# Stick-breaking attention schedule: order of the per-item PE products and of the matmuls that accumulate into the score banks

A Trainium2 kernel in raw Bass, reviewed for correctness before it was run.

## The reference

~~~python
import jax, jax.numpy as jnp
from jax import lax
import numpy as np
D_MODEL = 1024
BATCH = 1
SEQ = 512
DEPTH = 1
CHUNK = 64
SG_BLOCK = 128
A_WIDTH = 1024
A_GROUPS = 8
A_GROUP_DIM = A_WIDTH // A_GROUPS
B_WIDTH = 1024
B_GROUPS = 8
CONV_WIDTH = 3
D_FF = 4 * D_MODEL
N_BRANCHES = 2
EPS = 1e-6
IN_COLS = 2 * A_WIDTH + 3 * B_WIDTH + N_BRANCHES * D_MODEL
def rmsnorm(x, g):
    xf = x.astype(jnp.float32)
    y = xf * lax.rsqrt(jnp.mean(xf * xf, axis=-1, keepdims=True) + EPS)
    return (y * g.astype(jnp.float32)).astype(x.dtype)
def chunk_mask():
    c = jnp.arange(SG_BLOCK) // CHUNK
    return c[None, :] <= c[:, None]
def spatial_gating(u, v, w_s, b_s):
    bsz, s, _ = v.shape
    vb = v.reshape(bsz, s // SG_BLOCK, SG_BLOCK, A_GROUPS, A_GROUP_DIM)
    w = jnp.where(chunk_mask()[None], w_s, jnp.zeros_like(w_s))
    mixed = jnp.einsum('gij,bnjgc->bnigc', w, vb) + b_s.T[None, None, :, :, None]
    return u * mixed.reshape(bsz, s, A_WIDTH)
def causal_dwconv(z, w):
    s = z.shape[1]
    zp = jnp.pad(z, ((0, 0), (CONV_WIDTH - 1, 0), (0, 0)))
    y = w[0] * zp[:, 0:s]
    for k in range(1, CONV_WIDTH):
        y = y + w[k] * zp[:, k:k + s]
    return y
def first_inputs(seed: int = 0) -> dict:
    key = jax.random.key(seed)
    ks = jax.random.split(key, 16)
    f32 = jnp.float32
    nrm = lambda k, shape, scale: jax.random.normal(k, shape, f32) * scale
    return {
        "x": nrm(ks[0], (BATCH, SEQ, D_MODEL), 1.0),
        "norm_mix_g": 1.0 + nrm(ks[1], (DEPTH, D_MODEL), 0.1),
        "w_in": nrm(ks[2], (DEPTH, D_MODEL, IN_COLS), D_MODEL ** -0.5),
        "b_gate": nrm(ks[3], (DEPTH, N_BRANCHES * D_MODEL), 0.01),
        "norm_v_g": 1.0 + nrm(ks[4], (DEPTH, A_WIDTH), 0.1),
        "w_s": nrm(ks[5], (DEPTH, A_GROUPS, SG_BLOCK, SG_BLOCK), SG_BLOCK ** -0.5),
        "b_s": 1.0 + nrm(ks[6], (DEPTH, A_GROUPS, SG_BLOCK), 0.1),
        "conv_w": nrm(ks[7], (DEPTH, CONV_WIDTH, B_WIDTH), CONV_WIDTH ** -0.5),
        "w_proj_a": nrm(ks[8], (DEPTH, A_WIDTH, D_MODEL), A_WIDTH ** -0.5),
        "w_proj_b": nrm(ks[9], (DEPTH, B_WIDTH, D_MODEL), B_WIDTH ** -0.5),
        "w_out": nrm(ks[10], (DEPTH, D_MODEL, D_MODEL), D_MODEL ** -0.5),
        "norm_ff_g": 1.0 + nrm(ks[11], (DEPTH, D_MODEL), 0.1),
        "w_ff1": nrm(ks[12], (DEPTH, D_MODEL, D_FF), D_MODEL ** -0.5),
        "w_ff2": nrm(ks[13], (DEPTH, D_FF, D_MODEL), D_FF ** -0.5),
        "norm_final_g": 1.0 + nrm(ks[14], (D_MODEL,), 0.1),
    }
def first_block(x, norm_mix_g, w_in, b_gate, norm_v_g, w_s, b_s, conv_w, w_proj_a, w_proj_b,
              w_out, norm_ff_g, w_ff1, w_ff2, norm_final_g):
    split_at = [A_WIDTH, 2 * A_WIDTH, 2 * A_WIDTH + B_WIDTH, 2 * A_WIDTH + 2 * B_WIDTH,
                2 * A_WIDTH + 3 * B_WIDTH, 2 * A_WIDTH + 3 * B_WIDTH + D_MODEL]
    for l in range(DEPTH):
        h = rmsnorm(x, norm_mix_g[l])
        proj = jnp.einsum('bsd,dc->bsc', h, w_in[l])
        u, v, bg, cg, xs, ga, gb = jnp.split(proj, split_at, axis=-1)
        ga = ga + b_gate[l, :D_MODEL]
        gb = gb + b_gate[l, D_MODEL:]
        u = jax.nn.gelu(u, approximate=False)
        v = rmsnorm(jax.nn.gelu(v, approximate=False), norm_v_g[l])
        a = spatial_gating(u, v, w_s[l], b_s[l])
        c = bg * causal_dwconv(cg * xs, conv_w[l])
        m = (jax.nn.sigmoid(ga) * jnp.einsum('bsc,cd->bsd', a, w_proj_a[l])
             + jax.nn.sigmoid(gb) * jnp.einsum('bsc,cd->bsd', c, w_proj_b[l]))
        x = x + jnp.einsum('bsd,de->bse', m, w_out[l])
        hf = rmsnorm(x, norm_ff_g[l])
        z = jax.nn.relu(jnp.einsum('bsd,df->bsf', hf, w_ff1[l]))
        x = x + jnp.einsum('bsf,fd->bsd', z * z, w_ff2[l])
    return rmsnorm(x, norm_final_g)
Q_BLOCK = 128
SB_HEAD_DIM = 64
SB_HEADS = (D_MODEL // 2) // SB_HEAD_DIM
SB_WIDTH = SB_HEADS * SB_HEAD_DIM
GLA_HEADS = 4
GLA_DV = (D_MODEL // 2) // GLA_HEADS
GLA_DK = GLA_DV // 2
GLA_VWIDTH = GLA_HEADS * GLA_DV
GLA_KWIDTH = GLA_HEADS * GLA_DK
GLA_GATE_RANK = 16
GLA_TAU = 16.0
MIX_WIDTH = SB_WIDTH + GLA_VWIDTH
D_FF_2 = 2816
N_MOD = 6
IN_SPLITS = (SB_WIDTH, SB_WIDTH, SB_WIDTH,
             GLA_KWIDTH, GLA_KWIDTH, GLA_VWIDTH,
             GLA_VWIDTH, GLA_GATE_RANK)
IN_WIDTH = sum(IN_SPLITS)
def rms_norm(x, gain):
    xf = x.astype(jnp.float32)
    n = xf * lax.rsqrt(jnp.mean(xf * xf, axis=-1, keepdims=True) + EPS)
    return (n * gain.astype(jnp.float32)).astype(x.dtype)
def modulate(h, shift, scale):
    return h * (1 + scale[:, None, :]) + shift[:, None, :]
def stick_breaking_attention(q, k, v):
    B, S, H, d = q.shape
    q = q.transpose(0, 2, 1, 3)
    k = k.transpose(0, 2, 1, 3)
    v = v.transpose(0, 2, 1, 3)
    scale = d ** -0.5
    outs = []
    for i in range(S // Q_BLOCK):
        start = i * Q_BLOCK
        end = start + Q_BLOCK
        qb = q[:, :, start:end]
        kb = k[:, :, :end]
        vb = v[:, :, :end]
        z = jnp.einsum('bhqd,bhkd->bhqk', qb, kb).astype(jnp.float32) * scale
        t_pos = start + jnp.arange(Q_BLOCK)
        s_pos = jnp.arange(end)
        mask = s_pos[None, :] < t_pos[:, None]
        log_one_minus = jnp.where(mask, jax.nn.log_sigmoid(-z), 0.0)
        shifted = jnp.concatenate(
            [log_one_minus[..., 1:], jnp.zeros_like(log_one_minus[..., :1])], axis=-1)
        between = lax.cumsum(shifted, axis=3, reverse=True)
        weights = jnp.where(mask, jnp.exp(jax.nn.log_sigmoid(z) + between), 0.0)
        outs.append(jnp.einsum('bhqk,bhkd->bhqd', weights.astype(vb.dtype), vb))
    o = jnp.concatenate(outs, axis=2)
    return o.transpose(0, 2, 1, 3).reshape(B, S, H * d)
def gla_chunk_causal(q, k, v, log_alpha):
    B, S, H, dk = q.shape
    dv = v.shape[-1]
    nc = S // CHUNK
    qc = q.reshape(B, nc, CHUNK, H, dk).astype(jnp.float32) * (dk ** -0.5)
    kc = k.reshape(B, nc, CHUNK, H, dk).astype(jnp.float32)
    vc = v.reshape(B, nc, CHUNK, H, dv).astype(jnp.float32)
    la = log_alpha.reshape(B, nc, CHUNK, H, dk).astype(jnp.float32)
    cum = jnp.cumsum(la, axis=2)
    total = cum[:, :, -1]
    k_dec = kc * jnp.exp(total[:, :, None] - cum)
    chunk_kv = jnp.einsum('bnchk,bnchv->nbhkv', k_dec, vc)
    chunk_decay = jnp.exp(total).transpose(1, 0, 2, 3)
    def step(state, inp):
        decay, kv = inp
        state = decay[..., None] * state + kv
        return state, state
    s0 = jnp.zeros((B, H, dk, dv), jnp.float32)
    _, states = lax.scan(step, s0, (chunk_decay, chunk_kv))
    o = jnp.einsum('bnchk,nbhkv->bnchv', qc, states)
    return o.reshape(B, S, H * dv)
def causal_depthwise_conv(u, w, b):
    S = u.shape[1]
    up = jnp.pad(u, ((0, 0), (CONV_WIDTH - 1, 0), (0, 0)))
    out = b
    for j in range(CONV_WIDTH):
        out = out + w[j] * up[:, j:j + S]
    return out
def second_inputs(seed: int = 0) -> dict:
    key = jax.random.key(seed)
    ks = jax.random.split(key, 18)
    def nrm(k, shape, scale):
        return jax.random.normal(k, shape, jnp.float32) * scale
    L, D = DEPTH, D_MODEL
    return {
        "x": nrm(ks[0], (BATCH, SEQ, D), 1.0),
        "c": nrm(ks[1], (BATCH, D), 1.0),
        "w_ada": nrm(ks[2], (L, D, N_MOD * D), 0.5 * D ** -0.5),
        "b_ada": nrm(ks[3], (L, N_MOD * D), 0.01),
        "g_norm1": 1.0 + nrm(ks[4], (L, D), 0.02),
        "w_in": nrm(ks[5], (L, D, IN_WIDTH), D ** -0.5),
        "w_fg2": nrm(ks[6], (L, GLA_GATE_RANK, GLA_KWIDTH), GLA_GATE_RANK ** -0.5),
        "b_fg2": nrm(ks[7], (L, GLA_KWIDTH), 0.1),
        "g_gla_out": 1.0 + nrm(ks[8], (L, GLA_VWIDTH), 0.02),
        "w_out": nrm(ks[9], (L, MIX_WIDTH, D), MIX_WIDTH ** -0.5),
        "g_norm2": 1.0 + nrm(ks[10], (L, D), 0.02),
        "w_up": nrm(ks[11], (L, D, 2 * D_FF_2), D ** -0.5),
        "w_conv": nrm(ks[12], (L, CONV_WIDTH, 2 * D_FF_2), CONV_WIDTH ** -0.5),
        "b_conv": nrm(ks[13], (L, 2 * D_FF_2), 0.01),
        "w_down": nrm(ks[14], (L, D_FF_2, D), D_FF_2 ** -0.5),
        "g_final": 1.0 + nrm(ks[15], (D,), 0.02),
    }
def second_block(x, c, w_ada, b_ada, g_norm1, w_in, w_fg2, b_fg2, g_gla_out, w_out,
              g_norm2, w_up, w_conv, b_conv, w_down, g_final):
    B, S, _ = x.shape
    offsets = np.cumsum(IN_SPLITS)[:-1].tolist()
    for l in range(DEPTH):
        mod = jax.nn.silu(c) @ w_ada[l] + b_ada[l]
        shift1, scale1, gate1, shift2, scale2, gate2 = jnp.split(mod, N_MOD, axis=-1)
        h = modulate(rms_norm(x, g_norm1[l]), shift1, scale1)
        proj = h @ w_in[l]
        sb_q, sb_k, sb_v, gq, gk, gv, gg, gf = jnp.split(proj, offsets, axis=-1)
        o_sb = stick_breaking_attention(
            sb_q.reshape(B, S, SB_HEADS, SB_HEAD_DIM),
            sb_k.reshape(B, S, SB_HEADS, SB_HEAD_DIM),
            sb_v.reshape(B, S, SB_HEADS, SB_HEAD_DIM))
        log_alpha = jax.nn.log_sigmoid(
            (gf @ w_fg2[l] + b_fg2[l]).astype(jnp.float32)) / GLA_TAU
        o_gla = gla_chunk_causal(
            gq.reshape(B, S, GLA_HEADS, GLA_DK),
            gk.reshape(B, S, GLA_HEADS, GLA_DK),
            gv.reshape(B, S, GLA_HEADS, GLA_DV),
            log_alpha.reshape(B, S, GLA_HEADS, GLA_DK))
        oh = o_gla.reshape(B, S, GLA_HEADS, GLA_DV)
        oh = oh * lax.rsqrt(jnp.mean(oh * oh, axis=-1, keepdims=True) + EPS)
        o_gla = (oh.reshape(B, S, GLA_VWIDTH) * g_gla_out[l].astype(jnp.float32)
                 ).astype(x.dtype) * jax.nn.silu(gg)
        mixed = jnp.concatenate([o_sb.astype(x.dtype), o_gla], axis=-1) @ w_out[l]
        x = x + (1 + gate1[:, None, :]) * mixed
        h2 = modulate(rms_norm(x, g_norm2[l]), shift2, scale2)
        u = causal_depthwise_conv(h2 @ w_up[l], w_conv[l], b_conv[l])
        val, gte = jnp.split(u, 2, axis=-1)
        x = x + (1 + gate2[:, None, :]) * ((val * jax.nn.silu(gte)) @ w_down[l])
    return rms_norm(x, g_final)
def setup_inputs(seed=0):
    out = dict(first_inputs(seed))
    for name, value in second_inputs(seed + 1).items():
        if name != "x":
            out[name + "_2"] = value
    return out
def reference(
    x, norm_mix_g, w_in, b_gate, norm_v_g, w_s, b_s, conv_w, w_proj_a, w_proj_b, w_out,
    norm_ff_g, w_ff1, w_ff2, norm_final_g, c_2, w_ada_2, b_ada_2, g_norm1_2, w_in_2, w_fg2_2,
    b_fg2_2, g_gla_out_2, w_out_2, g_norm2_2, w_up_2, w_conv_2, b_conv_2, w_down_2, g_final_2,
):
    x = first_block(
        x, norm_mix_g, w_in, b_gate, norm_v_g, w_s, b_s, conv_w, w_proj_a, w_proj_b, w_out,
        norm_ff_g, w_ff1, w_ff2, norm_final_g,
    )
    return second_block(
        x, c_2, w_ada_2, b_ada_2, g_norm1_2, w_in_2, w_fg2_2, b_fg2_2, g_gla_out_2, w_out_2,
        g_norm2_2, w_up_2, w_conv_2, b_conv_2, w_down_2, g_final_2,
    )
_drawn_inputs = setup_inputs
def setup_inputs(seed=0):
    import zlib
    import numpy as np
    out = dict(_drawn_inputs(seed))
    spreads = {}
    factors = {'b_gate': 8.0,
     'g_norm1_2': 2.686,
     'g_gla_out_2': 6.492,
     'g_norm2_2': 3.897,
     'b_conv_2': 8.0,
     'g_final_2': 2.878}
    for name, (base, spread) in spreads.items():
        noise = np.random.default_rng([zlib.crc32(name.encode()), seed]).standard_normal(out[name].shape)
        drawn = base * np.exp(spread * noise) if base else spread * noise
        out[name] = __import__('jax').numpy.asarray(drawn.astype(out[name].dtype))
    for name, factor in factors.items():
        out[name] = (out[name] * factor).astype(out[name].dtype)
    return out
~~~

## The kernel before

This version passed the check below.

Parts that the change does not touch are left out, as marked.

~~~python
from contextlib import ExitStack
import concourse.bass as bass
from concourse import mybir
P = 128
S = 512
D = 1024
KT = D // P
HALF = KT // 2
HALF_S = S // 2
UNIT = 256
NBLK = S // P
EPS = 1e-6
F2 = 2816
SB_HEADS, SB_DIM = 8, 64
GLA_HEADS, DK, DV, CHUNK = 4, 64, 128, 64
NCH = S // CHUNK
RANK = 16
TAU = 16.0
NMOD = 6
F32 = mybir.dt.float32
F32R = mybir.dt.float32r
BF16 = mybir.dt.bfloat16
ALU = mybir.AluOpType
ACT = mybir.ActivationFunctionType
QUADS = [("v", 2), ("u", 2), ("ga", 2), ("pa", 2), ("cg", 2), ("xs", 2), ("bg", 2), ("gb", 2), ("pb", 2),
         ("out", 2), ("ff", 16), ("w2", 6), ("out2", 2), ("mlp", 12), ("last_up", 3), ("last_down", 1)]
FIRST = {}
for _name, _n in QUADS:
    FIRST[_name] = sum(n for _, n in QUADS[:len(FIRST)])
NQ = sum(n for _, n in QUADS)
OPERANDS = [("x0", 8), ("n1", 8), ("u", 8), ("bg", 8), ("pb", 8), ("n2", 8), ("ff", 32), ("n3", 8), ("gla", 4),
            ("n4", 16), ("mlp", 16), ("last", 6)]
MADE = {}
for _name, _n in OPERANDS:
    MADE[_name] = sum(n for _, n in OPERANDS[:len(MADE)])
VALUES = [(name, n) for name, n in OPERANDS if name not in ("x0", "bg", "n2")]
VALUED = {}
for _name, _n in VALUES:
    VALUED[_name] = sum(n for _, n in VALUES[:len(VALUED)])
C_NMIX, C_BGATE, C_NV, C_CONV, C_NFF, C_C, C_NFIN = 0, 8, 24, 32, 56, 64, 72
C_BADA, C_G1, C_BFG, C_GGLA, C_G2, C_GFIN = 128, 176, 184, 186, 190, 198
C_WCONV, C_BCONV = 256, 388
F2T = 2 * F2 // P
LAST_K = (F2 - 2 * D) // P
DOWN = [(0, 1), (1, 1), (0, 0), (1, 0), (2, 0), (2, 1), (3, 0), (3, 1)]
DOWN_STEP = {part: n for n, part in enumerate(DOWN)}
ADA = 3 * P
ADA_NOW = 10
ADA_LATE = [range(30, 37), range(37, 39), range(39, 48)]
HEADS_AT_ONCE = 2
PARTS = 4
ITEMS = [[(2, 0), (3, 2 * P)], [(1, 0)], [(0, 0)]]
N_ITEMS = len(ITEMS) * SB_HEADS // HEADS_AT_ONCE
TILE_KINDS = [("v", 4), ("q", 2), ("k", 2), ("gk", 2), ("gv", 4), ("q", 2), ("k", 2), ("gq", 2), ("gg", 4)]
MIX_TILES = []
for _name, _n in TILE_KINDS:
    _seen = sum(kind == _name for kind, _ in MIX_TILES)
    MIX_TILES += [(_name, _seen + m) for m in range(_n)]
MIX_TILE = {kind: t for t, kind in enumerate(MIX_TILES)}
Z_BOUND = 40.0
VALUE_WEIGHTS = {4: (0,), 5: (1, 2), 6: (3,), 7: ()}
BEHIND_TILE = {0: (4,), 1: (), 2: (), 3: (5, 6), 4: (7,), 5: (8, 9)}
def mixer_schedule():
    attend = {(8, 0): 0, (9, 1): 1, (10, 2): 2, (11, 3): 3, (13, 1): 4, (14, 3): 5, (17, 0): 6, (17, 3): 7, (18, 3): 8,
              (19, 3): 9, (20, 3): 10, (21, 3): 11, (22, 3): 12, (23, 3): 13}
    others = {(9, 0): [("k_dec", 0)], (9, 3): [("turn_k", 0)], (10, 0): [("k_dec", 1)], (10, 3): [("turn_k", 1)],
              (11, 1): [("turn_gv", 0)], (12, 1): [("turn_gv", 1)], (13, 1): [("turn_gv", 2)], (14, 1): [("turn_gv", 3)],
              (15, 0): [("kv", 0)], (15, 2): [("kv", 1)], (16, 0): [("kv", 2)], (16, 2): [("kv", 3)],
              (23, 1): [("gated", 0), ("gated", 1)]}
    behind = {}
    for n in range(4):
        for part, kind in ((0, "o"), (3, "turn_o")):
            at = (23, 3) if (kind, n) == ("turn_o", 3) else (19 + n, part)
            others[at] = [(kind, n)] + others.get(at, [])
        behind[(19 + n, 0)] = [("ms", n)]
        behind[(19 + n, 1)] = [("unit", n)]
    order = [("tile", 0)]
    for t in range(1, 4):
        order += [("tile", t)]
    order += [("part", (4, 0, 6)), ("part", (4, 6, KT)), ("fg", 0), ("tile", 5), ("fg", 1), ("tile", 6), ("fg", 2), ("decayed", 0),
              ("tile", 7)]
    shaped, split = [], []
    for t in range(8, 24):
        for part in range(PARTS):
            order.append(("part", (t, part * KT // PARTS, (part + 1) * KT // PARTS)))
            order += others.get((t, part), [])
            if split:
                order.append(("lo", split.pop()))
            if shaped:
                split.append(shaped.pop())
                order.append(("sp", split[0]))
            order += behind.get((t, part), [])
            if (t, part) == (22, 1):
                order.append(("silu", 0))
            step = attend.get((t, part))
            if step is not None:
                if step < N_ITEMS:
                    order.append(("z", step))
                    shaped.append(step)
                if step == 0:
                    order.append(("decayed", 1))
                if 1 <= step <= N_ITEMS:
                    order.append(("tri", step - 1))
                if step >= 2:
                    order.append(("pv", step - 2))
    order += [("silu", 1), ("gated", 2), ("gated", 3)]
    return order
MIXER = mixer_schedule()
def vector_order():
    def ends_tile(event):
        return event[0] == "tile" or (event[0] == "part" and event[1][2] == KT)
    order, held, late = [], None, []
    for event in MIXER:
        if event[0] in ("tile", "part"):
            if held is not None:
                order += [held] + late
            held, late = None, []
            if ends_tile(event):
                held = event
        elif held is None or event[0] in ("turn_k", "turn_gv", "turn_o", "z", "lo") or event in (("fg", 1), ("fg", 2)):
            order.append(event)
        else:
            late.append(event)
    return order + ([held] if held is not None else []) + late
VECTOR_MIXER = vector_order()
AUX2 = {e: n for n, e in enumerate(e for e in MIXER if e[0] in ("fg", "turn_k", "turn_gv", "kv", "o", "turn_o"))}
def item(m):
    pair, kind = m // len(ITEMS), m % len(ITEMS)
    blocks = [(i, P * i, S - P * i, c0) for i, c0 in ITEMS[kind]]
    return pair, kind, blocks, sum(width for _, _, width, _ in blocks)
def build(nc, a, out):
    ctx = ExitStack()
    with ctx:
        def sb(name, cols, dt=F32, parts=P):
            return ctx.enter_context(nc.sbuf_tensor(name, [parts, cols], dt))
        def sem(name):
            return ctx.enter_context(nc.semaphore(name))
        scratch = ExitStack()
        under_hi0 = scratch.enter_context(nc.sbuf_tensor("under_hi0", [P, KT * S], F32))
        under_lo0 = scratch.enter_context(nc.sbuf_tensor("under_lo0", [P, KT * S], F32))
        scores_r = scratch.enter_context(nc.sbuf_tensor("scores_low", [P, 6 * S], F32R))
        yb_r = scratch.enter_context(nc.sbuf_tensor("scores_high", [P, 4 * S], F32R))
        kept_r = scratch.enter_context(nc.sbuf_tensor("down_weights_hi", [P, KT * S], F32R))
        mixw = scratch.enter_context(nc.sbuf_tensor("mix_weights", [P, 8 * P], F32))
        scratch.enter_context(nc.sbuf_tensor("under_weights_hi", [P, 4 * KT * P], F32))
        mixb = scratch.enter_context(nc.sbuf_tensor("mix_bias", [P, 8 * P], F32))
        scratch.close()
        hi0 = sb("operand_hi0", KT * S, F32R)
        lo0 = sb("operand_lo0", KT * S, F32R)
        shared = sb("ada_or_attention", 6 * S)
        yb = sb("conv_or_gate", 4 * S)
        kept = sb("kept", KT * S)
        w_hi_five = sb("weights_hi", 5 * KT * P, F32R)
        w_lo_five = sb("weights_lo", 5 * KT * P, F32R)
        w_hi_all, w_lo_all, value_hi, value_lo = (
            w[:, first * KT * P:(first + 4) * KT * P] for first in (1, 0) for w in (w_hi_five, w_lo_five))
        w_hi, w_lo = ([w[:, k * KT * P:(k + 1) * KT * P] for k in range(4)] for w in (w_hi_all, w_lo_all))
        hi1 = sb("operand_hi1", KT * S, F32R)
        lo1 = sb("operand_lo1", KT * S, F32R)
        OP = [(hi0, lo0), (hi1, lo1)]
        raw = [sb(f"raw{j}", KT * UNIT) for j in range(2)]
        x = sb("x_features", KT * S)
        gates = sb("gates", KT * S)
        table = sb("vector_table", 512)
        mod = sb("modulation", NMOD * KT)
# ... lines 166 to 180 left out
        gain2 = sb("gain_of_two_norms", KT)
        neg_one = sb("minus_ones", P, F32R)
        neg_tri = sb("minus_lower_triangle", P, F32R)
        before = sb("key_before_query", P)
        epsc = sb("eps", 1)
        def banks(name, n):
            return ctx.enter_context(nc.psum_tensor(name, [P, n * S], F32))[:, :]
# ... lines 188 to 191 left out
        Z = [two_aux, two_banks]
# ... lines 193 to 200 left out
        E = [shared[:, 2 * j * S:2 * (j + 1) * S] for j in range(3)]
        E_lo = [scores_r[:, 2 * j * S:2 * (j + 1) * S] for j in range(3)]
        E_hi = [yb_r[:, 2 * j * S:2 * (j + 1) * S] for j in range(2)]
        later = [None, ssum[:, :], under_lo0[:, 6 * S:6 * S + 6 * P]]
        GG = [gates[:, n * S:(n + 1) * S] for n in (0, 1, 4, 5)]
        GG_PAIRS = [gates[:, c * S:(c + 2) * S] for c in (0, 4)]
# ... lines 207 to 219 left out
        X_BANKS = [aux[3], ps[3], ps[2], aux[2]]
# ... lines 221 to 225 left out
        gate_dram = nc.dram_tensor("gate_by_feature", (1, D), F32, kind="Internal").ap()
# ... lines 227 to 259 left out
        reset_ready, gate_done = sem("reset_ready"), sem("gate_done")
        z_done, z_low, z_exp, z_log, sp_raw, sp_done, sp_hi, sp_lo, tri_done, w_exp, w_masked, pv_done, later_done = (
            sem(n) for n in ("z_done", "z_low", "z_exp", "z_log", "sp_raw", "sp_done", "sp_hi", "sp_lo", "tri_done", "w_exp",
                             "w_masked", "pv_done", "later_done"))
        attn_hi, attn_lo = sem("attn_hi"), sem("attn_lo")
        rows_landed, gate_written = sem("rows_landed"), sem("gate_written")
# ... lines 266 to 273 left out
        F = FIRST
        MIX_Q = F["w2"]
        mixer_columns = [2 * S, 2 * S + UNIT, 0, S, 3 * S + UNIT, 4 * S, 4 * S + UNIT, UNIT, S + UNIT, 3 * S,
                         5 * S, 5 * S + UNIT]
        def gate_columns(part):
            return hi0[:, 0:KT * 2 * RANK].rearrange("p (k e n) -> p k e n", e=2, n=RANK)[:, :, part, :]
        def heads(buf, c0, width):
            return buf.rearrange("p (e n) -> p e n", e=HEADS_AT_ONCE)[:, :, c0:c0 + width]
        def diagonals(buf, kind):
            if kind == 0:
                return buf.rearrange("p (e b n) -> p e b n", e=HEADS_AT_ONCE, n=2 * P)[:, :, :, 0:P]
            return heads(buf, 0, P)
        def x_free(d):
# ... lines 287 to 290 left out
        NORM = {name: n for n, name in enumerate(["n1", "n2", "n3", "between", "n4", "n4 late"])}
        SUM = {name: n for n, name in enumerate(["n2", "between", "n4"])}
# ... lines 293 to 302 left out
        @block.sync
        def _(sp):
            xt = a["x"][0].rearrange("(b p) n -> p b n", p=P)
            def load_x(c):
                cs = slice(c * 2 * P, (c + 1) * 2 * P)
                sp.dma_start(gates[:, :].rearrange("p (b n) -> p b n", b=NBLK)[:, :, cs], xt[:, :, cs])\
                  .then_inc(x_loaded[c], 16)
            def unit(q, j, w, row_tile, column, k_tiles=KT):
                if not (isinstance(q, int) and q == 0):
                    sp.wait_ge(w_lo_done, 4 * (q - 1) + 2 * j + 2)
                sp.dma_start(raw[j][:, 0:k_tiles * UNIT].rearrange("p (k n) -> p k n", n=UNIT),
                             rows(w)[:, bass.ds(row_tile, k_tiles), bass.ds(column, UNIT)])\
                  .then_inc(raw_landed[j], 16)
            def columns(q0, w, c0, n=2):
                with sp.Fori(0, n) as i:
                    for j in range(2):
                        unit(q0 + i, j, w, 0, c0 + 2 * UNIT * i + UNIT * j)
            w_in = a["w_in"][0]
            for half, landed in enumerate((first_landed, raw_landed[0])):
                load_x(half)
                ks = slice(half * HALF, (half + 1) * HALF)
                sp.dma_start(raw[0][:, :].rearrange("p (k n) -> p k n", n=UNIT)[:, ks, :],
                             rows(w_in)[:, ks, D:D + UNIT]).then_inc(landed, 16)
            for c in range(2, 4):
# ... lines 327 to 338 left out
            columns(F["out"], a["w_out"][0], 0)
            with sp.Fori(0, 4) as c:
                for part in range(2):
                    with sp.Fori(0, 2) as i:
                        q = F["ff"] + 4 * c + 2 * part + i
                        for j in range(2):
# ... lines 345 to 351 left out
            w_up, w_down = a["w_up_2"][0], a["w_down_2"][0]
            with sp.Fori(0, 2) as c:
                with sp.Fori(0, 4) as i:
                    for j in range(2):
                        unit(F["mlp"] + 6 * c + i, j, w_up, 0, D * c + UNIT * i + F2 * j)
                with sp.Fori(0, 2) as i:
                    for j in range(2):
                        unit(F["mlp"] + 6 * c + 4 + i, j, w_down, KT * c, 2 * UNIT * i + UNIT * j)
            sp.dma_start(down_raw.rearrange("p (k n) -> p k n", n=S), rows(w_down)[:, 2 * KT:2 * KT + LAST_K, S:2 * S])\
              .then_inc(down_landed, 16)
            for i in range(3):
# ... lines 363 to 366 left out
            for b in range(NBLK):
                sp.wait_ge(dve_scaled, 2 * b + 2 if b < 3 else 7)
                if b < 3:
                    sp.dma_start(out_rows[b], gates[:, b * D:(b + 1) * D]).then_inc(out_written, 16)
                else:
                    sp.dma_start(out_rows[b][:, S:D], gates[:, b * D + S:(b + 1) * D]).then_inc(out_written, 16)
            sp.wait_ge(out_written, 5 * 16)
        @block.gpsimd
        def _(pool):
            pool.memset(ident[:, :], 0.0).then_inc(masks_begun, 1)
            pool.memset(neg_tri[:, :].bitcast(F32), -1.0).then_inc(masks_begun, 1)
            pool.memset(before[:, :], 1.0).then_inc(masks_begun, 1)
            pool.wait_ge(masks_begun, 3)
            pool.affine_select(out=ident[:, :], in_=ident[:, :], compare_op=ALU.not_equal, fill=1.0, base=0,
                               pattern=[[-1, P]], channel_multiplier=1).then_inc(consts, 1)
            pool.affine_select(out=neg_tri[:, :], in_=neg_tri[:, :].bitcast(F32), compare_op=ALU.is_ge, fill=0.0, base=0,
                               pattern=[[-1, P]], channel_multiplier=1).then_inc(consts, 1)
            pool.affine_select(out=before[:, :], in_=before[:, :], compare_op=ALU.is_gt, fill=0.0, base=0,
# ... lines 385 to 387 left out
            pool.memset(eps_sq, EPS * EPS).then_inc(consts, 1)
            pool.memset(neg_one[:, :].bitcast(F32), -1.0).then_inc(consts, 1)
            pool.memset(epsc[:, :], EPS).then_inc(consts, 1)
            pool.wait_ge(x_loaded[3], 16)
# ... lines 392 to 414 left out
            pool.dma_start(gate_row[:, :], gate_dram[0].partition_broadcast(P)).then_inc(rows_landed, 16)
            def gate_weights(buf, width, c0, signal):
                w = buf[:, 0:LAST_K * width].rearrange("p (k n) -> p k n", n=width)
                pool.tensor_tensor(w, w, gate_row[:, c0:c0 + width].unsqueeze(1).to_broadcast([P, LAST_K, width]),
                                   ALU.mult).then_inc(signal, 1)
            pool.wait_ge(rows_landed, 2 * 16)
# ... lines 421 to 426 left out
        def _(pe):
# ... lines 428 to 437 left out
            def products(q, tiles, op, ready, first, last, k_tiles=KT, bank=None, slot=None):
                a_hi, a_lo = OP[op]
                for kt in range(first, last):
# ... lines 441 to 443 left out
                    for k in tiles:
                        wh, wl = (w[k if slot is None else slot][:, kt * P:(kt + 1) * P] for w in (w_hi, w_lo))
                        dst = ps[k] if bank is None else bank
                        pe.matmul(dst[:, :], wh, ah, start=(kt == 0), stop=False)
                        pe.matmul(dst[:, :], wh, al, start=False, stop=False)
                        mm = pe.matmul(dst[:, :], wl, ah, start=False, stop=(kt == k_tiles - 1))
                        if kt == k_tiles - 1:
                            mm.then_inc(tile_done, 1)
# ... lines 452 to 482 left out
            def sum_squares(norm):
# ... lines 484 to 495 left out
                for b in range(NBLK):
                    pe.matmul(aux[0][:, b:b + 1], sums[:, b * P:(b + 1) * P], mean_w, start=(b == 0), stop=False,
                              skip_group_check=True)
                if norm == "n3":
                    pe.wait_ge(ada_step, 1 + KT * (NMOD * KT // 3))
# ... lines 501 to 504 left out
                for b in range(NBLK):
                    mm = pe.matmul(aux[0][:, b:b + 1], last[:, b * P:(b + 1) * P], mean_w, start=False,
                                   stop=(b == NBLK - 1), skip_group_check=True)
                mm.then_inc(norm_summed, 1)
            def spread_rms(norm, bank=1):
# ... lines 510 to 644 left out
            def low_rank():
                pe.wait_ge(gf_lo, 1)
                for kt in range(KT):
                    c0 = kt * 2 * RANK
                    pe.matmul(aux[2][0:2 * RANK, :], hi0[:, c0:c0 + 2 * RANK], hi1[:, kt * S:(kt + 1) * S],
                              start=(kt == 0), stop=(kt == KT - 1), skip_group_check=True)
                    mm = pe.matmul(aux[2][0:RANK, :], hi0[:, c0:c0 + RANK], lo1[:, kt * S:(kt + 1) * S],
                                   start=False, stop=(kt == KT - 1), skip_group_check=True)
                return mm
            def chunk_products(r):
# ... lines 655 to 663 left out
            def read_states(r):
                pair, first = r // 2, r % 2 * NCH // 2
                for m in range(NCH // 2):
                    c = first + m
                    st = (pair * NCH + c) * DV
                    for e in range(2):
                        part = slice(e * DK, (e + 1) * DK)
                        mm = pe.matmul(aux[2][part, m * DV:(m + 1) * DV], gq[pair][part, c * CHUNK:(c + 1) * CHUNK],
                                       states[part, st:st + DV], start=(m == 0), stop=True, skip_group_check=True)
                return mm
            def mixer_tile(t, first=0, last=KT):
                stream(MIX_Q + t // 4, (t % 4,), 1, first=first, last=last, free=mix_slot(MIX_TILES[t - 2]), bank=ps[t % 2],
                       slot=3 if t == 4 else None)
            def value_blocks(blocks, ready=None):
                for kt in range(KT):
# ... lines 679 to 681 left out
                    for b in blocks:
                        ah, al = (op[:, kt * S + b * P:kt * S + (b + 1) * P] for op in OP[1])
                        dst = ps[b % 2].rearrange("p (t n) -> p t n", n=P)
                        pe.matmul(dst, ah, wh, start=(kt == 0), stop=False)
                        pe.matmul(dst, al, wh, start=False, stop=False)
                        mm = pe.matmul(dst, ah, wl, start=False, stop=(kt == KT - 1))
                        if kt == KT - 1:
                            mm.then_inc(tile_done, 1)
            for event in MIXER:
                kind, n = event
                if kind == "tile":
                    if n == 0:
                        for k in range(4):
                            pe.wait_ge(w_lo_done, 4 * MIX_Q + k + 1)
                            pe.wait_ge(bank_read[k], MIX_Q)
                        value_blocks((0, 1), made(MADE["n3"]))
                    elif 1 < n < 4:
                        pe.wait_ge(*mix_slot(("v", n - 2)))
                        value_blocks((n,))
                    elif n >= 4:
                        mixer_tile(n)
                    if n == 1:
                        sum_squares("between")
                    if n == 2:
                        pe.wait_ge(mod_done, 7)
                        spread_rms("between", 3)
                elif kind == "part":
                    mixer_tile(*n)
                elif kind == "turn_gv":
                    pe.wait_ge(*mix_slot(("gv", n)))
                    fill(event, lambda: turn_into_aux2(tb(n % 2)))
                elif kind == "fg" and n == 0:
                    fill(event, low_rank)
                elif kind == "fg":
                    if n == 1:
                        pe.wait_ge(small_loaded, 64)
                    fill(event, lambda: pe.matmul(aux[2][:, :], wfg[:, (n - 1) * P:n * P], gf_t, start=True, stop=True))
                elif kind == "turn_k":
                    pe.wait_ge(k_dec, n + 1)
                    fill(event, lambda: turn_into_aux2(gate_y[n]))
                elif kind == "kv":
                    fill(event, lambda: chunk_products(n))
                elif kind == "o":
                    pe.wait_ge(g_state, (NCH - 1) * (n // 2 + 1))
                    pe.wait_ge(*mix_slot(("gq", n // 2)))
                    fill(event, lambda: read_states(n))
                elif kind == "turn_o":
                    fill(event, lambda: turn_into_aux2(tb(n % 2)))
                elif kind == "z":
                    pair, which, blocks, width = item(n)
                    if which == 0:
                        pe.wait_ge(*mix_slot(("k", pair)))
                    if n >= 2:
                        pe.wait_ge(w_exp, n - 1)
                    q_t, k_t = tile(gates, pair), tile(gates, 4 + pair)
                    for i, t0, cols, c0 in blocks:
                        for e in range(HEADS_AT_ONCE):
                            part = slice(e * SB_DIM, (e + 1) * SB_DIM)
                            mm = pe.matmul(Z[n % 2][:, e * S + c0:e * S + c0 + cols], k_t[part, t0:t0 + P], q_t[part, t0:S],
                                           start=(c0 == 0), stop=True, skip_group_check=True)
                    mm.then_inc(z_done, 1)
                elif kind == "tri":
                    pair, which, blocks, width = item(n)
                    halves, zb = (E_hi[n % 2], E_lo[n % 3]), Z[n % 2]
                    pe.wait_ge(sp_lo, n + 1)
                    for e in range(HEADS_AT_ONCE):
                        for sp in halves:
                            pe.matmul(zb[:, e * S:e * S + width], neg_tri[:, :], sp[:, e * S:e * S + width],
                                      start=False, stop=True, skip_group_check=True)
                    if which > 0:
                        pe.wait_ge(later_done, 4 * pair + 2 * which)
                    for e in range(HEADS_AT_ONCE):
                        if which == 0:
                            for sp in halves:
                                mm = pe.matmul(zb[:, e * S + P:e * S + 2 * P], neg_one[:, :],
                                               sp[:, e * S + 2 * P:e * S + 3 * P], start=False, stop=True,
                                               skip_group_check=True)
                        else:
                            cols = (which + 1) * P
                            mm = pe.matmul(zb[:, e * S + P:e * S + P + cols], neg_one[:, :].bitcast(F32),
                                           later[which][:, e * cols:(e + 1) * cols], start=False, stop=True,
                                           skip_group_check=True)
                    mm.then_inc(tri_done, 1)
                elif kind == "pv":
                    pair, which, blocks, width = item(n)
                    pe.wait_ge(w_masked, n + 1)
                    if n == 0:
                        pe.wait_ge(*mix_slot(("v", 3)))
                        pe.wait_ge(x_kept, 5 + KT)
                    if which == 0 and pair > 0:
                        pe.wait_ge(attn_lo, pair)
                    for i, t0, cols, c0 in blocks:
                        for e in range(HEADS_AT_ONCE):
                            h = HEADS_AT_ONCE * pair + e
                            mm = pe.matmul(aux[3][e * SB_DIM:(e + 1) * SB_DIM, t0:S],
                                           v_tok[:, i * S + h * SB_DIM:i * S + (h + 1) * SB_DIM],
                                           E[n % 3][:, e * S + c0:e * S + c0 + cols], start=(which == 0 and c0 == 0),
                                           stop=True, skip_group_check=True)
                    mm.then_inc(pv_done, 1)
            def mixer_made(kt):
                if kt < 4:
                    pe.wait_ge(attn_lo, kt + 1)
                else:
                    pe.wait_ge(operand, MADE["gla"] + kt - 3)
            for k in range(4):
                pe.wait_ge(bank_read[k], F["out2"])
            stream_quad(F["out2"], 0, mixer_made)
            def half_products(tiles, op, h, signal, ready=None, first=0, last=KT):
                a_hi, a_lo = OP[op]
                for kt in range(first, last):
                    if ready is not None:
                        ready(kt)
                    columns = slice(kt * S + h * HALF_S, kt * S + (h + 1) * HALF_S)
                    for k in tiles:
                        wh, wl = w_hi[k][:, kt * P:(kt + 1) * P], w_lo[k][:, kt * P:(kt + 1) * P]
                        dst = ps[k][:, tokens(h)]
                        pe.matmul(dst, wh, a_hi[:, columns], start=(kt == 0 and h == 0), stop=False, skip_group_check=True)
                        pe.matmul(dst, wh, a_lo[:, columns], start=False, stop=False, skip_group_check=True)
                        mm = pe.matmul(dst, wl, a_hi[:, columns], start=False, stop=(kt == KT - 1), skip_group_check=True)
                        if kt == KT - 1 and signal is not None:
                            mm.then_inc(signal, 1)
            def sum_half(h):
                pe.wait_ge(half_sum, 3 * (h + 1))
                pe.wait_ge(half_sq, 4 * (h + 1))
                for j, sums in enumerate((ssum[:, :], tb(1))):
                    for b in (2 * h, 2 * h + 1):
                        mm = pe.matmul(aux[0][:, b:b + 1], sums[:, b * P:(b + 1) * P], mean_w,
                                       start=(j == 0 and b == 2 * h), stop=(j == 1), skip_group_check=True)
                mm.then_inc(norm_summed, 1)
            def spread_half(h, bank):
                pe.wait_ge(inv_done, NORM["n4"] + h + 1)
                for b in (2 * h, 2 * h + 1):
                    mm = pe.matmul(aux[bank][:, b * P:(b + 1) * P],
                                   rms[:, NBLK + b:NBLK + b + 1].to_broadcast([P, P]), ident[:, :], start=True, stop=True)
                mm.then_inc(norm_spread, 1)
            def n4_made(h):
                return lambda kt: pe.wait_ge(operand, MADE["n4"] + KT * h + kt + 1)
            q = F["out2"] + 1
            for k in range(4):
                pe.wait_ge(w_lo_done, 4 * q + k + 1)
                pe.wait_ge(bank_read[k], q)
                half_products((k,), 0, 0, half_done)
# ... lines 824 to 855 left out
            def turn_block(b):
# ... lines 857 to 859 left out
                for n in range(KT):
                    pe.matmul(down_banks[b][n // 4][:, n % 4 * P:(n % 4 + 1) * P], tile(x, n)[:, b * P:(b + 1) * P],
                              ident[:, :], start=(n % 4 == 0), stop=True, is_transpose=True, skip_group_check=True)
            def down_products(parts, ready=None):
                a_hi, a_lo = OP[0]
                for kt in range(LAST_K):
                    if ready is not None:
                        ready(kt)
                    for b, half in parts:
# ... lines 869 to 876 left out
                        for lhs, rhs in ((ah, wh), (al, wh), (ah, wl)):
                            mm = pe.matmul(dst, lhs, rhs, start=False, stop=(kt == LAST_K - 1), skip_group_check=True)
                        if kt == LAST_K - 1:
                            mm.then_inc(down_done, 1)
# ... lines 881 to 892 left out
        def _(act):
# ... lines 894 to 1112 left out
            def low_rank_weights():
                act.activation(gate_columns(0), raw_gf[:, :].rearrange("p (k n) -> p k n", n=RANK),
                               ACT.Copy).then_inc(gf_hi, 1)
            norm("n3", 1, 0, low_rank_weights, preload=False)
            for event in MIXER:
                kind, n = event
# ... lines 1119 to 1179 left out
                elif kind == "z":
# ... lines 1181 to 1184 left out
                    act.activation(e, e, ACT.Ln, bias=one).then_inc(z_log, 1)
                elif kind == "sp":
                    width = item(n)[3]
                    act.wait_ge(sp_done, n + 1)
                    if n >= 2:
                        act.wait_ge(tri_done, n - 1)
                    act.activation(heads(E_hi[n % 2], 0, width), heads(E[n % 3], 0, width), ACT.Copy).then_inc(sp_hi, 1)
                elif kind == "tri":
                    pair, which, blocks, width = item(n)
                    act.wait_ge(tri_done, n + 1)
                    if which < 2:
                        act.wait_ge(later_done, 4 * pair + 2 * which + 2)
                    act.activation(heads(E[n % 3], 0, width), heads(Z[n % 2], 0, width), ACT.Exp).then_inc(w_exp, 1)
                elif kind == "pv" and n % len(ITEMS) == 2:
                    pair = n // len(ITEMS)
                    act.wait_ge(pv_done, n + 1)
# ... lines 1201 to 1292 left out
        def _(dve):
# ... lines 1294 to 1447 left out
            dve.wait_ge(table_kept, 3)
            def ada(piece, kts, sums=acc[:, :], late=False):
                if kts[0] == 0:
                    dve.wait_ge(ada_landed, 16 * (piece + 1))
# ... lines 1452 to 1461 left out
            ADA_PART = {1: range(0, 4), 2: range(4, KT)}
# ... lines 1463 to 1528 left out
            def first_layer(c, i):
                for k in range(4):
# ... lines 1531 to 1538 left out
                    if n == KT - 1:
                        rest(0, n, tA[n % 2][:, :], MADE["ff"] + KT * c + n, settle=False)
            def second_layer(c, i):
                for k in range(4):
# ... lines 1543 to 1609 left out
            for event in VECTOR_MIXER:
# ... lines 1611 to 1685 left out
                elif kind == "z":
                    width = item(n)[3]
                    dve.wait_ge(z_done, n + 1)
                    if n >= 3:
                        dve.wait_ge(pv_done, n - 2)
                    dve.tensor_scalar(heads(E[n % 3], 0, width), heads(Z[n % 2], 0, width), Z_BOUND, None,
                                      ALU.min).then_inc(z_low, 1)
                elif kind == "sp":
                    pair, which, blocks, width = item(n)
                    e = heads(E[n % 3], 0, width)
                    dve.wait_ge(z_log, n + 1)
                    dve.tensor_tensor(e, heads(Z[n % 2], 0, width), e, ALU.max).then_inc(sp_raw, 1)
                    dve.wait_ge(sp_raw, n + 1)
                    d = diagonals(E[n % 3], which)
                    mask = before[:, :].unsqueeze(1)
                    if which == 0:
                        mask = mask.unsqueeze(1)
                    dve.tensor_tensor(d, d, mask.to_broadcast(list(d.shape)), ALU.mult).then_inc(sp_done, 1)
                    dve.wait_ge(sp_done, n + 1)
                    if which == 0:
                        if pair > 0:
                            dve.wait_ge(tri_done, n - 1)
                        dve.tensor_copy(heads(later[1], 0, P), heads(E[n % 3], 0, P)).then_inc(later_done, 1)
                        dve.tensor_tensor(heads(later[1], P, P), heads(E[n % 3], P, P), heads(E[n % 3], 2 * P, P),
                                          ALU.add).then_inc(later_done, 1)
                    elif which == 1:
                        dve.wait_ge(later_done, 4 * pair + 2)
                        if pair > 0:
                            dve.wait_ge(tri_done, n - 1)
                        dve.tensor_copy(heads(later[2], 0, P), heads(E[n % 3], 0, P)).then_inc(later_done, 1)
                        dve.tensor_tensor(heads(later[2], P, 2 * P), heads(E[n % 3], P, 2 * P), heads(later[1], 0, 2 * P),
                                          ALU.add).then_inc(later_done, 1)
                elif kind == "lo":
                    pair, which, blocks, width = item(n)
                    dve.wait_ge(sp_hi, n + 1)
                    if which < 2:
                        dve.wait_ge(later_done, 4 * pair + 2 * which + 2)
                    dve.tensor_tensor(heads(E_lo[n % 3], 0, width), heads(E[n % 3], 0, width),
                                      heads(E_hi[n % 2].bitcast(F32), 0, width), ALU.subtract).then_inc(sp_lo, 1)
                elif kind == "pv" and n % len(ITEMS) == 2:
                    pair = n // len(ITEMS)
                    dve.wait_ge(attn_hi, pair + 1)
# ... lines 1728 to 1847 left out
INPUTS = ["x", "norm_mix_g", "w_in", "b_gate", "norm_v_g", "w_s", "b_s", "conv_w", "w_proj_a", "w_proj_b", "w_out",
          "norm_ff_g", "w_ff1", "w_ff2", "norm_final_g", "c_2", "w_ada_2", "b_ada_2", "g_norm1_2", "w_in_2", "w_fg2_2", "b_fg2_2",
          "g_gla_out_2", "w_out_2", "g_norm2_2", "w_up_2", "w_conv_2", "b_conv_2", "w_down_2", "g_final_2"]
def kernel(**inputs):
    import numpy as np
    from concourse import bacc
    from concourse.bass_utils import run_bass_kernel_spmd
    nc = bacc.Bacc("TRN2", target_bir_lowering=False, num_devices=1)
    arrays, aps = {}, {}
    for name in INPUTS:
        array = np.ascontiguousarray(inputs[name])
        arrays[f"in_{name}"] = array
        aps[name] = nc.dram_tensor(f"in_{name}", array.shape, mybir.dt.from_np(array.dtype), kind="ExternalInput").ap()
    out = nc.dram_tensor("out", (1, S, D), F32, kind="ExternalOutput").ap()
# ... lines 1862 to 1865 left out
~~~

## The change

The change tries to keep the tensor engine from idling in the attention pipeline. In each step the value product of the item two steps back now comes before the triangular product of the item one step back. Within the triangular product, the matmuls that subtract the later key blocks' totals are issued first, because their operand `later[which]` is ready one item earlier. Only the products that read the split softplus then wait on `sp_lo`.

~~~diff
--- before.py
+++ after.py
@@ -98,12 +98,12 @@
                     order.append(("z", step))
                     shaped.append(step)
                 if step == 0:
                     order.append(("decayed", 1))
+                if step >= 2:
+                    order.append(("pv", step - 2))
                 if 1 <= step <= N_ITEMS:
                     order.append(("tri", step - 1))
-                if step >= 2:
-                    order.append(("pv", step - 2))
     order += [("silu", 1), ("gated", 2), ("gated", 3)]
     return order
 MIXER = mixer_schedule()
 def vector_order():
@@ -742,26 +742,25 @@
                     mm.then_inc(z_done, 1)
                 elif kind == "tri":
                     pair, which, blocks, width = item(n)
                     halves, zb = (E_hi[n % 2], E_lo[n % 3]), Z[n % 2]
+                    if which > 0:
+                        cols = (which + 1) * P
+                        pe.wait_ge(later_done, 4 * pair + 2 * which)
+                        for e in range(HEADS_AT_ONCE):
+                            pe.matmul(zb[:, e * S + P:e * S + P + cols], neg_one[:, :].bitcast(F32),
+                                      later[which][:, e * cols:(e + 1) * cols], start=False, stop=True,
+                                      skip_group_check=True)
                     pe.wait_ge(sp_lo, n + 1)
-                    for e in range(HEADS_AT_ONCE):
-                        for sp in halves:
-                            pe.matmul(zb[:, e * S:e * S + width], neg_tri[:, :], sp[:, e * S:e * S + width],
-                                      start=False, stop=True, skip_group_check=True)
-                    if which > 0:
-                        pe.wait_ge(later_done, 4 * pair + 2 * which)
                     for e in range(HEADS_AT_ONCE):
                         if which == 0:
                             for sp in halves:
-                                mm = pe.matmul(zb[:, e * S + P:e * S + 2 * P], neg_one[:, :],
-                                               sp[:, e * S + 2 * P:e * S + 3 * P], start=False, stop=True,
-                                               skip_group_check=True)
-                        else:
-                            cols = (which + 1) * P
-                            mm = pe.matmul(zb[:, e * S + P:e * S + P + cols], neg_one[:, :].bitcast(F32),
-                                           later[which][:, e * cols:(e + 1) * cols], start=False, stop=True,
-                                           skip_group_check=True)
+                                pe.matmul(zb[:, e * S + P:e * S + 2 * P], neg_one[:, :],
+                                          sp[:, e * S + 2 * P:e * S + 3 * P], start=False, stop=True,
+                                          skip_group_check=True)
+                        for sp in halves:
+                            mm = pe.matmul(zb[:, e * S:e * S + width], neg_tri[:, :], sp[:, e * S:e * S + width],
+                                           start=False, stop=True, skip_group_check=True)
                     mm.then_inc(tri_done, 1)
                 elif kind == "pv":
                     pair, which, blocks, width = item(n)
                     pe.wait_ge(w_masked, n + 1)
~~~

## The check

The check is the build for the chip, then a run in the instruction-level simulator with its race detector on. The run must end, and the outputs must be finite and agree with the reference within bounds. The ways it can end:

A. it passes
B. a data race: two accesses to the same memory (SBUF, PSUM or DRAM) that nothing orders, a PSUM bank conflict among them
C. a semaphore race: a wait that different increments can meet, or an increment or clear that is not ordered with a wait and can change what the wait sees
D. deadlock or hang: instructions wait on each other for ever, whether the build finds the cycle, the simulator stops, or the run times out
E. NaN or inf turns up in an output or on the way
F. wrong values: finite, but they differ from the reference by more than the check allows
G. a read of memory that was never written or still holds another tile's data, or an access out of bounds
H. the build refuses the kernel: no space, an operand or instruction that the hardware rules do not allow, or a check of the builder such as low-precision accumulation
I. the chip stops the program with an error

## The review, before the run

**Score banks `Z[n % 2]` (highest risk).** The life of one item has five stages:
- PE `z` writes the bank.
- DVE `z` reads it (`ALU.min`).
- DVE `sp` reads it again: `dve.tensor_tensor(e, heads(Z[n % 2], 0, width), e, ALU.max)`.
- PE `tri` accumulates into it.
- ACT reads it for the last `Exp`.

Before the change, every `tri` write stood behind `pe.wait_ge(sp_lo, n + 1)`. DVE `lo(n)` raises `sp_lo` after `sp_hi`, which follows `sp_done(n)`, so that wait also closed the second DVE read.

Now for `which > 0` the first writes to `zb` stand behind only `pe.wait_ge(later_done, 4 * pair + 2 * which)`. Item 1 (pair 0, which 1) waits for 2. Those two increments come from `sp(0)`. Item 2 waits for 4, which `sp(1)` supplies. In every case the count proves that `sp(n-1)` ran and says nothing of `sp(n)`, the reader of this bank.

The columns overlap. Item 1 writes `e*S+P : e*S+3P`, and `sp(1)` reads `0 : 3P` of each half.

**Can another PE wait supply the order?** Item 1 has `z(1)` at (9,1), `sp(1)` at (9,2) and `tri(1)` at (10,2). The visible PE waits in between include:
- `turn_k(0)`: `k_dec` ≥ 1, and `k_dec(0)` sits at (9,0), before `sp(1)`. Its `fill` should concern the earlier `fg(2)` use of aux2.
- Tile 10: the slot of tile 8, whose evacuation comes before `sp(1)`.
- `z(2)`: `w_exp` ≥ 1, which is ACT's `tri(0)` from step 1, ahead of ACT's `sp(1)`.
- `pv(0)`: `w_masked` ≥ 1, the mask of item 0, which needs only that same exponential.

None reaches `sp(1)`. Moving `pv` earlier does not help, since it waits on item n-1.

Item 2 looks the same. `turn_gv(0)` waits for tile 10, whose evacuation comes before `sp(2)`. Item 7, from (17,3) to (18,3), has tile 18's wait on tile 16, which does not reach `sp(7)`.

Items 4 and 5 do seem covered, by the tile 13 and tile 15 evacuations after their `sp`. Items 8 and 10 may be covered through `turn_o`. One uncovered item is enough.

The numbers could survive. `max` with the softplus picks the softplus for scores below `Z_BOUND`, and the early matmul only subtracts from Z. The fault is therefore an unordered PSUM write against a DVE read in one bank and the same quadrants. The Trainium skill's PSUM page calls such an overlap a collision error.

**Accumulation.** `z` still opens each bank with `start=(c0 == 0)`, and all `tri` matmuls use `start=False`. Reordering the addends is harmless. The last matmul is always a `neg_tri` product, so `mm` is defined and `tri_done` still rises once per item.

**`later` buffers.** The DVE overwrites wait `tri_done >= n - 1`. The final matmul of `tri` follows the `later` reads in PE order. Safe.

**`E_hi`, `E_lo`.** Both kinds of product that read them remain behind `sp_lo`. ACT's reuse still waits on `tri_done`. Safe.

**`pv` before `tri`.** At step 4, `pv(2)` needs `w_masked` 3. That needs ACT's `tri(2)` from step 3, already issued. ACT `pv(2)` needs `pv_done` 3, and DVE `pv(2)` needs `attn_hi` 1. Neither needs `tri(3)`. `pv(3)` waits `attn_lo` 1 at step 5. At step 13 only `pv(11)` remains. No cycle, and the counts are unchanged.

**Reuse of `E[n % 3]`.** DVE `z(n)` waits `pv_done >= n - 2`, and `pv(n-3)` was issued at step n-1. Safe.

**Shapes and dtypes.** The operands are the same as before. `neg_one` is still bitcast for the fp32 `later` product. No new build rule is touched.

**Least trusted place:** the first matmul loop in `tri` for `which > 0`, at item 1. The remaining doubt is an ordering through a line left out, such as the engine that raises `w_masked`.

A 0.13, B 0.79, C 0.01, D 0.02, E 0.01, F 0.02, G 0.01, H 0.005, I 0.005

Forecast: B.

## The result

The version failed with a data race.

~~~text
PsumBankConflict: PSUM bank conflict (core 0): PE WRITE(bank23) and the earlier DVE READ(bank23) both use PSUM bank 2, partitions 0-31, and nothing orders them: the earlier instruction is DVE instruction #636 and engine PE is only synchronized with DVE instructions through #635. Two engines may not access one 2048-byte PSUM bank within the same 32-partition quadrant at the same time, reads included and whether or not their bytes overlap (here partitions 0-127 on DVE and 0-127 on PE): the bank is one single-ported RAM per partition and the hardware does not arbitrate. On trn2 the NEFF runs to completion and NRT reports TRAINIUM_NC_ERROR_TYPE_PSUM_COLLISION (NRT_EXEC_COMPLETED_WITH_ERR, code 1004), a colliding read can return corrupted data and a colliding Activation or DVE write is mostly dropped; measured for every pairing of a PE write, an Activation read or write and a DVE read or write in one block, clean across quadrants and across banks. Order the two with a semaphore wait, or put them on different banks. (neuron-cc's scheduler fences such pairs, in a pass concourse does not run; Tile serializes the accesses to each PSUM bank.)
Prior Instruction I-9455 : DVE TensorTensor wait:S[z_log]>=2 out=[dt.float32@ada_or_attention_set+1024:[[3072, 128], [512, 2], [1, 384]]] in=[dt.float32@bank23_set:[[1024, 128], [512, 2], [1, 384]], dt.float32@ada_or_attention_set+1024:[[3072, 128], [512, 2], [1, 384]]] op=AluOpType.max  update:S[sp_raw]++1
Current Instruction I-3838 :  PE Matmult wait:S[later_done]>=2 out=[dt.float32@bank23_set+128:[[1024, 128], [1, 256]]] in=[dt.float32@square_sums_set:[[512, 128], [1, 256]], dt.float32@minus_ones_set:[[128, 128], [1, 128]]] start_tensor_calc=False stop_tensor_calc=True tile_size=(128, 128) tile_position=(0, 0) 
~~~

## The repair

A later version passed the same check. Against the failing version:

~~~diff
--- before.py
+++ after.py
@@ -740,18 +740,19 @@
                             mm = pe.matmul(Z[n % 2][:, e * S + c0:e * S + c0 + cols], k_t[part, t0:t0 + P], q_t[part, t0:S],
                                            start=(c0 == 0), stop=True, skip_group_check=True)
                     mm.then_inc(z_done, 1)
                 elif kind == "tri":
                     pair, which, blocks, width = item(n)
                     halves, zb = (E_hi[n % 2], E_lo[n % 3]), Z[n % 2]
                     if which > 0:
                         cols = (which + 1) * P
                         pe.wait_ge(later_done, 4 * pair + 2 * which)
+                        pe.wait_ge(sp_raw, n + 1)
                         for e in range(HEADS_AT_ONCE):
                             pe.matmul(zb[:, e * S + P:e * S + P + cols], neg_one[:, :].bitcast(F32),
                                       later[which][:, e * cols:(e + 1) * cols], start=False, stop=True,
                                       skip_group_check=True)
                     pe.wait_ge(sp_lo, n + 1)
                     for e in range(HEADS_AT_ONCE):
                         if which == 0:
                             for sp in halves:
                                 pe.matmul(zb[:, e * S + P:e * S + 2 * P], neg_one[:, :],
~~~

## Why

**The fault.** Both accesses in the message belong to item 1.

- The DVE instruction waits `S[z_log]>=2`. In `dve.wait_ge(z_log, n + 1)` that is n = 1. It is `dve.tensor_tensor(e, heads(Z[n % 2], 0, width), e, ALU.max)`, and its input `[[1024, 128], [512, 2], [1, 384]]` on `bank23` is both halves of `Z[1]` at the item's width of 3 * 128 = 384.
- The PE instruction waits `S[later_done]>=2` and writes 256 columns from `bank23_set+128`. In `4 * pair + 2 * which` and `(which + 1) * P` that is pair 0, which 1, head e = 0. It is the first matmul of the new early loop.

So the matmul writes columns 128 to 383 of the first half, and DVE reads columns 0 to 383 of both halves.

**Why nothing orders them.** `later_done` rises twice in `sp` for which 0 and twice for which 1. Item 1 waits for 2, and `sp(0)` makes both increments. The wait shows that the operand `later[1]` is complete. It says nothing of `sp(1)`, whose first instruction reads the bank about to be written.

Before the change, every write of `tri` stood behind `pe.wait_ge(sp_lo, n + 1)`. On DVE, `lo(n)` comes after `sp(n)` and waits on `sp_hi`, which ACT raises only after `sp_done`. That one wait therefore protected two things: the operands `E_hi` and `E_lo`, and the read of `Z`. The early loop does not read `E_hi` or `E_lo`, so the wait looked unnecessary for it, but the second protection was lost.

In `MIXER` order, `z(1)` is at (9, 1), `sp(1)` at (9, 2) and `tri(1)` at (10, 2). The other PE waits in between do not close the gap. The message says PE is synchronized with DVE only through #635, and the reading instruction is #636.

**The repair.** The added line is `pe.wait_ge(sp_raw, n + 1)`.

- `sp_raw` is raised by the `ALU.max` instruction itself, once per item, so n + 1 means that item n's read has completed.
- The other DVE read, `ALU.min` in `z`, is earlier in DVE order and raises `z_low`. The max also waits for `z_log`, which ACT's Ln over the same `E` buffer raises; the ACT lines just before that Ln are left out.
- ACT's visible read of `Z` is the Exp after `tri_done`, so it needs no new wait.

This is a cure. The increment sits on the very instruction that must finish first, and the later version passed the same check. It adds no cycle: `sp_raw` comes before `sp_done`, `sp_hi` and `sp_lo` of the same item, and PE waits on `sp_lo` a few lines later anyway. The early start survives in part, since the early matmuls do not wait for item n's mask, its `later` update or its hi/lo split.

**What has nothing to do with it.** The repair leaves `pv` ahead of `tri`, and leaves `neg_one` ahead of `neg_tri` for which 0. Items with which 0 keep all their `tri` writes behind `sp_lo`. The `later_done` wait stays as the order for the operand.

**Not settled.** The message shows one pair. Whether items 2, 4, 5, 7, 8, 10 and 11 also lacked an order is not run. The repair puts the wait on all of them. How close in time the two accesses came is not shown either.

## On a chip

It could do harm if the two accesses overlap in time. The Trainium skill's PSUM page reports, from trn2 measurements, that a PE write against a VectorE read in one bank and quadrant raises a collision error (status 1004) and that the colliding read mostly returns wrong data. Whether this kernel's timing makes them overlap is not shown.

## The review in hindsight

The review was right on letter, place and item. The deciding step was to ask what the new wait's count proves: "the count proves that `sp(n-1)` ran and says nothing of `sp(n)`, the reader of this bank." It then compared the column ranges, `e*S+P : e*S+3P` against `0 : 3P`, which are the extents in the message. It also went through the other PE waits between `sp(1)` and `tri(1)` to see whether one of them carried the order by accident. That search is what turned a suspicion into a forecast.

Its separation of values from ordering also held. It argued that the numbers could survive, and still chose the race.

Its list of further items, uncovered (2 and 7) or covered (4, 5 and perhaps 8 and 10), remains unconfirmed. The run names item 1 only, and the forecast did not need the rest.

## What to carry to other kernels

When a matmul is moved ahead of a semaphore wait, list everything that wait ordered: the operands it made ready, and also the earlier readers of the PSUM bank the matmul writes. A wait that proves the operand ready does not prove the destination free. Count which item's increments satisfy it, and if they belong to the previous item, check, for each engine that reads the bank, that some wait orders this item's read before the write; here the missing one was on the semaphore that the DVE's last read raises. Reordering the accumulating matmuls changes the sum by rounding at most, but a PE write and a VectorE read of one bank and quadrant still have to be ordered.
